# A change to a kernel

A Trainium2 kernel in raw Bass. Each change is traced through the code before it is run; then its result is given, and at the end why.

## The inputs

From the reference program:

~~~python
D_MODEL = 1024
BATCH = 1
SEQ = 512
DEPTH = 1
CHUNK = 64
Q_BLOCK = 128
FOX_HEADS = 8
FOX_HEAD_DIM = 64
FOX_WIDTH = FOX_HEADS * FOX_HEAD_DIM
DIFF_HEADS = 4
DIFF_HEAD_DIM = 64
DIFF_V_DIM = 2 * DIFF_HEAD_DIM
DIFF_WIDTH = DIFF_HEADS * DIFF_V_DIM
N_BRANCH = 2
IN_COLS = 3 * FOX_WIDTH + FOX_HEADS + 3 * DIFF_WIDTH + N_BRANCH * D_MODEL
N_GROUPS = 4
EXPERTS_PER_GROUP = 8
N_EXPERTS = N_GROUPS * EXPERTS_PER_GROUP
TOP_K_EXPERT = 2
D_EXPERT = D_MODEL // 2
MOE_BLOCK = 128
EPS = 1e-6
MIX_WIDTH = D_MODEL
NSA_WIDTH = MIX_WIDTH // 2
NSA_HEAD_DIM = 64
NSA_HEADS = NSA_WIDTH // NSA_HEAD_DIM
NSA_KV_HEADS = 2
NSA_GROUP = NSA_HEADS // NSA_KV_HEADS
NSA_KV_WIDTH = NSA_KV_HEADS * NSA_HEAD_DIM
CMP_STRIDE = 16
CMP_BLOCK = 2 * CMP_STRIDE
CMP_HIDDEN = 4 * NSA_HEAD_DIM
SEL_BLOCK = 64
N_SELECT = 16
WINDOW = 512
FORCED_SCORE = 1.0e4
MLSTM_WIDTH = MIX_WIDTH - NSA_WIDTH
MLSTM_HEADS = 4
MLSTM_V_DIM = MLSTM_WIDTH // MLSTM_HEADS
MLSTM_QK_DIM = MLSTM_V_DIM // 2
def setup_inputs(seed=0):
    out = dict(first_inputs(seed))
    for name, value in second_inputs(seed + 1).items():
        if name != "x":
            out[name + "_2"] = value
    return out
def setup_inputs(seed=0):
    import zlib
    import numpy as np
    out = dict(_drawn_inputs(seed))
    spreads = {}
    factors = {'lam_q1': 8.0,
     'g_subln': 2.99,
     'b_group': 6.534,
     'b_expert': 4.48,
     'g_final': 3.643,
     'cmp_pos_k_2': 64.0,
     'cmp_pos_v_2': 7.589,
     'conv_b_2': 6.98,
     'mlstm_norm_2': 3.799,
     'mix_norm_post_2': 3.595,
     'xattn_norm_pre_2': 4.37,
     'mem_norm_2': 2.757,
     'xattn_norm_post_2': 16.22,
     'ffn_norm_pre_2': 12.398,
     'ffn_norm_post_2': 24.637}
    for name, (base, spread) in spreads.items():
        noise = np.random.default_rng([zlib.crc32(name.encode()), seed]).standard_normal(out[name].shape)
        drawn = base * np.exp(spread * noise) if base else spread * noise
        out[name] = __import__('jax').numpy.asarray(drawn.astype(out[name].dtype))
    for name, factor in factors.items():
        out[name] = (out[name] * factor).astype(out[name].dtype)
    return out
~~~

## The kernel

This version passes the check below. Parts that the changes do not touch are left out, as marked.

~~~python
from contextlib import ExitStack
from itertools import chain
import numpy as np
import concourse.bass as bass
from concourse import mybir
F32 = mybir.dt.float32
FR = mybir.dt.float32r
U32 = mybir.dt.uint32
ALU = mybir.AluOpType
ACT = mybir.ActivationFunctionType
AX = mybir.AxisListType.X
# ... lines 12 to 18 stand in the diff
KC = 4096
NA = 12352
PCOL = {}
# ... lines 22 to 26 left out
        PCOL[name] = (at, at + n)
        at += n
    return at
NPAR = param_layout()
# ... lines 31 to 43 left out
class Signals:
# ... lines 45 to 50 left out
    def sem(self, name):
        if name not in self.sems:
            self.sems[name] = self.ctx.enter_context(self.nc.semaphore(name.replace(" ", "_")))
        return self.sems[name]
    def of(self, eng):
        def done(name, *events, by=1):
# ... lines 57 to 60 left out
            return self.sem(name), by
# ... lines 62 to 79 left out
    def ends(self, stage):
        return [("end", stage, e) for e in ("pe", "ve", "se", "ge") if ("end", stage, e) in self.table]
def build(nc, io):
    with ExitStack() as ctx:
        S = Signals(nc, ctx)
        def sb(name, cols, parts=128, dt=F32):
            return ctx.enter_context(nc.sbuf_tensor(name, [parts, cols], dt))
# ... lines 87 to 91 left out
        ring0 = sb("ring0", 2 * KC)
        arena, arena_r = both("arena", KC + NA)
        Sf, Sr = both("split", 8192)
        Hf, Hr = both("h", 8192)
        OT, OTr = both("ot", 4096)
        junk = sb("junk", 2048)
        con = sb("con", NCON)
        par = sb("par", NPAR)
# ... lines 100 to 102 left out
        idx = sb("idx", 64, dt=U32)
        eidu = sb("eidu", NEX + 1, dt=U32)
        idxx = sb("idxx", 2 * NEX, dt=U32)
        PS = [ctx.enter_context(nc.psum_tensor(f"ps{i}", [128, 512], F32)) for i in range(8)]
        smat = [0]
        def small(n):
# ... lines 109 to 118 left out
        def carve(at, n):
            assert at + n <= NA, (at, n)
            return arena[:, KC + at:KC + at + n]
# ... lines 122 to 124 left out
        def thirds(ap, k):
            return ap.rearrange("p (k n) -> p k n", k=k)
        ident, ones = C("ident"), C("ones")
# ... lines 128 to 131 left out
        sw_hi, sw_lo = OTr[:, 3072:3360], OTr[:, 3360:3648]
        halves = [junk[:, 0:1024], junk[:, 1024:2048]]
# ... lines 134 to 144 stand in the diff
        def dense(job, name, c0, n, kc=8, k0=0, mode="F", group=None):
            e = len(entries)
# ... lines 147 to 155 left out
            src = io[name][k0 * 128:(k0 + kc) * 128, c0:c0 + n].rearrange("(k p) n -> p k n", p=128)
# ... lines 157 to 164 left out
        for h in range(2):
            dense(f"wo{h}", "w_o", 512 * h, 512, mode="T", group="g")
# ... lines 167 to 176 stand in the diff
        dense("cs", W2, 512, 512, group="n")
        dense("wn", W2, 1024, 256, group="n")
# ... lines 179 to 192 left out
        for c in range(6):
            n = 512 if c < 5 else 256
            dense(f"fg{c}", "w_gate_up_2", 512 * c, n, group="u")
# ... lines 196 to 202 stand in the diff
                more_first = len(place)
                place += extra_places
            if c == jobs["w1"][31]:
                lent_away = True
            if c == og_entry:
                lent_away, lent_back = False, len(place)
                place.append(2)
            if len(place) < len(entries) and not (place[c] in extra_places and len(place) >= moe_end) \
# ... lines 211 to 216 stand in the diff
            e, ks, cs, _, _ = pieces[p]
            kc, n = ks.stop - ks.start, cs.stop - cs.start
# ... lines 219 to 232 left out
        rows = carve(10240, 1024)
# ... lines 234 to 241 left out
        def carve_r(at, n):
            return arena_r[:, KC + at:KC + at + n]
# ... lines 244 to 271 left out
        w36, b36 = carve(7168, 288), carve(7456, 36)
        R = [7500]
# ... lines 274 to 280 left out
        def Cr(name):
            a, b = DCOL[name]
# ... lines 283 to 292 stand in the diff
        m1, m2, p32, ed = v3(1), v3(1), v3(32), v3(1)
        O8, e8, W8, rk8, q8 = v3(32, 8), v3(1, 8), v3(1, 8), v3(1, 8), v3(32, 8)
        O1, O2, wa, wb = O8[:, 0:4, :], O8[:, 4:8, :], W8[:, 0:4, :], W8[:, 4:8, :]
        Cn, Ck5 = v3(32, 5), v3(32, 5)
        Ck, cnt = Ck5[:, 0:4, :], Ck5[:, 4, :]
        B8 = rt(8 * 64).rearrange("p (t w n) -> p t w n", t=8, w=2)
        R8 = v3(CAP, 8)
        ex, t32, exs, cin = rt(32), rt(32), rt(32), rt(32)
        eid = rt(NEX + 1)
# ... lines 302 to 307 stand in the diff
            return ap[:, 0:n].rearrange("p (o n) -> p o n", o=1).broadcast_to([128, m, n])
# ... lines 309 to 359 left out
        def program(live):
# ... lines 361 to 364 left out
            def take(*key, hold=False, banks=None):
                banks = banks or pool[0]
                n = turn.get(banks, 0)
                while banks[n % len(banks)] in held:
                    n += 1
                turn[banks] = n + 1
                b = banks[n % len(banks)]
                if holder[b] is not None:
                    for w in pe_at(("free",) + holder[b]):
                        te.wait_ge(*w)
                holder[b], where[key] = key, b
                if hold:
                    held.add(b)
                return PS[b]
            def give(*key):
                held.discard(where[key])
            def bank(*key):
                return PS[where[key]]
            def mm(out, lhsT, rhs, start, stop):
                return te.matmul(out, lhsT, rhs, start=start, stop=stop)
            def mm3(out, lhsT, rhs, start, stop):
                (ah, al), (bh, bl) = lhsT, rhs
                mm(out, ah, bh, start, False)
                mm(out, ah, bl, False, False)
                return mm(out, al, bh, False, stop)
            own = [0, 0]
            def vstep(ins, *events):
                own[0] += 1
                ins.then_inc(*ve_done("vector step", ("vstep", own[0]), *events))
                for w in ve_at(("vstep", own[0])):
                    ve.wait_ge(*w)
# ... lines 396 to 410 left out
            def sp_load(e):
                view, src = entries[e]
                sp.dma_start(view(SLOT[place[e]]), src).then_inc(
                    *sp_done(f"weights in place {place[e]}", ("load", e), by=16))
# ... lines 415 to 496 left out
            def go(beats, n):
                for _ in range(n):
                    next(beats, None)
            def go_on(beats):
                for _ in beats:
                    pass
# ... lines 503 to 590 left out
                    it.then_inc(*pe_done("tiles turned", ("turned", nm, t, half)))
# ... lines 592 to 629 left out
                        *ve_done("tiles gained", ("gained", nm, t, half), ("free", "norm", nm, t, half)))
# ... lines 631 to 643 left out
            def se_small(src, n, name):
                se.copy(sw_hi[:, 0:n], src).then_inc(*se_done("small weights high", ("small high", name)))
            def ve_small(src, n, name):
                for w in ve_at(("small high", name)):
                    ve.wait_ge(*w)
                ve.tensor_tensor(sw_lo[:, 0:n], src, sw_hi[:, 0:n].bitcast(F32), ALU.subtract).then_inc(
                    *ve_done("small weights low", ("small", name)))
# ... lines 651 to 1058 left out
            def se_fox():
# ... lines 1060 to 1063 left out
                for part, u in steps(32, 2, 3, True):
# ... lines 1065 to 1076 left out
                    elif part == "E" and i == 3 and h % 4 == 3:
                        for w in se_at(("mixed", "ft", u)):
                            se.wait_ge(*w)
                        se.copy(fqT[:, h // 2, :], bank("fo", h // 2)[:, :]).then_inc(
# ... lines 1081 to 1137 left out
            def ge_gates():
# ... lines 1139 to 1142 left out
                for half in range(2):
                    for c in range(4 * half, 4 * half + 4):
                        for w in ge_at(("branch", "a", half, c % 4), ("branch", "b", half, c % 4)):
                            ge.wait_ge(*w)
                        ge.tensor_tensor(gaT[:, c, :], gaT[:, c, :], gbT[:, c, :], ALU.add).then_inc(
# ... lines 1148 to 1160 left out
            def ve_wo():
                for half in range(2):
                    def add(t):
# ... lines 1164 to 1166 left out
                        ve.tensor_tensor(xs, xs, bank(f"wo{half}", t)[:, :], ALU.add).then_inc(
# ... lines 1168 to 1170 left out
            def sp_first():
# ... lines 1172 to 1176 left out
                for t in range(4):
                    sp.dma_start(X3[:, t, :], io["x"][128 * t:128 * t + 128, :]).then_inc(
                        *sp_done(f"x tile {t}", ("x back", t), by=16))
                sp.dma_start(rc, io["rcon"]).then_inc(*sp_done("routing constants", ("rc",), by=16))
# ... lines 1181 to 1186 stand in the diff
                if task[0] == "flip" and task[2]:
                    t = task[1]
                    return ([t - 1] if t else []) + ([3] if t == 3 else [])
                return []
            def pe_router():
                for task in norm_tasks(4):
                    pe_norm("g_moe", *task)
                    for t in logits_after(task):
                        ps = take("logits", t)
                        for w in pe_at(("small", "36"), ("normlow", "g_moe", t, 0), ("normlow", "g_moe", t, 1)):
# ... lines 1197 to 1203 stand in the diff
                for w in pe_at(("rc",), ("Cn",)):
                    te.wait_ge(*w)
# ... lines 1206 to 1208 left out
                it.then_inc(*pe_done("ranks", ("ranks",)))
# ... lines 1210 to 1212 left out
                for n in range(8):
                    it = mm(ps[0:CAP, 0:64], R8[:, n, :], B8[:, n, :, :], n == 0, n == 7)
                it.then_inc(*pe_done("ranks", ("idx sum",)))
# ... lines 1216 to 1228 stand in the diff
            def ge_router():
                for w in ge_at(*S.ends("wo")):
                    ge.wait_ge(*w)
                for i in range(2):
                    ge.memset(XG[i], 0.0).then_inc(*ge_done("gather places cleared", ("cleared", i)))
# ... lines 1234 to 1236 left out
            def ve_onehot(dst, src, mx, n, mn):
# ... lines 1238 to 1240 left out
                vstep(ve.tensor_reduce(mn, dst, AX, ALU.min))
                vstep(ve.tensor_tensor(dst, io_b, mn.broadcast_to([128, 4, n]), ALU.is_equal))
# ... lines 1243 to 1249 stand in the diff
                        for w in ve_at(("logits", t)):
                            ve.wait_ge(*w)
                        vstep(ve.tensor_tensor(L[:, t, :], bank("logits", t)[:, 0:36], b36, ALU.add),
                              ("free", "logits", t))
# ... lines 1254 to 1286 left out
                vstep(ve.tensor_copy(Ck5, bank("ranks")[:, 0:160].rearrange("p (t n) -> p t n", t=5)),
                      ("free", "ranks"))
# ... lines 1289 to 1295 left out
                vstep(ve.tensor_scalar(idx[0:CAP, :], bank("idx")[0:CAP, 0:64], 8192.0, None, ALU.add),
                      ("idx",), ("free", "idx"))
            def sp_router():
                for t in range(4):
                    for w in sp_at(("normed", "g_moe", t)):
# ... lines 1301 to 1310 stand in the diff
                ge.indirect_dma_start(out=XG[b % 2][0:CAP, :], out_offset=None, in_=hd,
# ... lines 1312 to 1318 stand in the diff
                        te.wait_ge(*w)
                    for k in range(4):
                        kk = 4 * half + k
# ... lines 1322 to 1328 stand in the diff
                    gain = par[:, ga + 4 * half:ga + 4 * half + 4].rearrange("p (k o) -> p k o", o=1)\
                        .broadcast_to([128, 4, CAP])
                    for w in ve_at(("xt", b, half), *after):
                        ve.wait_ge(*w)
# ... lines 1333 to 1339 stand in the diff
                    for s in pe_at(("xd", b, 0), ("xd", b, 1), ready[w]):
                        te.wait_ge(*s)
                    for c in range(4):
                        for k in range(8):
# ... lines 1344 to 1362 stand in the diff
                    for s in pe_at(("hid", b), ready):
                        te.wait_ge(*s)
                    for k in range(4):
# ... lines 1366 to 1377 stand in the diff
                    *ve_done(f"{sig}vector copies", ("y", b, 1), ("free", "down", b, 1)))
            def ge_scatter(b, sig):
                for w in ge_at(("y", b, 0), ("y", b, 1)):
                    ge.wait_ge(*w)
                ge.indirect_dma_start(out=yd, out_offset=bass.IndirectOffsetOnAxis(ap=places(b, 1), axis=0),
                                      in_=YO[b % 2][0:CAP, :], in_offset=None, bounds_check=1023,
                                      oob_is_err=False).then_inc(
# ... lines 1385 to 1478 stand in the diff
                for b in range(32):
                    sp_used(entry_of(b, 0), entry_of(b, 1))
# ... lines 1481 to 1487 stand in the diff
                    eng.wait_ge(*w)
# ... lines 1489 to 1497 left out
            def xtake(*key):
# ... lines 1499 to 1503 left out
                xheld[b], where[key] = key, b
# ... lines 1505 to 1526 stand in the diff
                def body(b):
                    ge_gather(b, "x ", [("xt", b - 2, 1)] if b > 33 else [])
                    ge_scatter(b, "x ")
                    if b == NBLK - 1:
                        for w in ge_at(("out", b - 1), ("out", b)):
                            ge.wait_ge(*w)
                        ge.memset(XG[0][0:1, 0:1], 0.0).then_inc(*ge_done("x rows all out", ("xall",)))
                    S.close("ge", f"x {b - 32}")
                extra(ge, ge_at, body)
            def sp_extra():
                def body(b):
                    for w in range(3):
# ... lines 1539 to 1544 left out
                        src = io[name][bass.ds(e, 1), :, :] if live else io[name][0:1, :, :]
                        sp.dma_start(XW[w], src.rearrange("e (k p) n -> p (e k) n", p=128)).then_inc(
                            *sp_done(f"x weights {w}", ("xload", b, w), by=16))
                extra(sp, sp_at, body)
            def sp_combine():
                for w in sp_at(*S.ends("experts"), *EXPERTS_DONE):
                    sp.wait_ge(*w)
                sp.dma_start(gfin, io["g_final"].partition_broadcast(128)).then_inc(
# ... lines 1553 to 1597 left out
            def pe_X(job, kinds, base):
                c0 = base
                for p in jobs[job]:
                    hi, lo = piece(p)
                    for c in range(2):
                        ms = slice(128 * c, 128 * c + 128)
                        for t in range(4 if kinds[c0 + c - base] == "T" else 1):
# ... lines 1605 to 1616 left out
                            it.then_inc(*pe_done("products", ("prod X", c0 + c, t), *used))
                    c0 += 2
            def split_evac(at, eng, done, g, c, key, dst, src):
# ... lines 1620 to 1622 left out
                it.then_inc(*done("vector copies" if g == 0 else "scalar copies", (key, g), ("free", "X", c, 0)))
            def X_evacs(eng, at, done, lead, g):
# ... lines 1625 to 1629 left out
                for c, kdst, vdst in ((2, kS, vS), (4, kW, vW)):
# ... lines 1631 to 1634 left out
                    for t in range(g, 4, 2):
# ... lines 1636 to 1639 left out
                        it.then_inc(*done("vector copies" if g == 0 else "scalar copies", (f"values{c}", t),
# ... lines 1641 to 2546 left out
        S.table, S.live = S.fresh, True
# ... lines 2548 to 2601 left out
    par = np.concatenate([
        cols(g["g_mix"]), cols(g["b_gate"]), cols(g["g_subln"]), cols(g["g_moe"]), cols(g["mix_norm_pre_2"]),
        cols(g["xattn_norm_pre_2"]), cols(g["mem_norm_2"]), cols(g["ffn_norm_pre_2"]), cols(g["mlstm_norm_2"]),
        cols(g["conv_b_2"]), cw, cols(g["cmp_pos_k_2"]), cols(g["cmp_pos_v_2"]), rows(g["b_fgate"]), rows(gb2[0]),
        rows(gb2[1])], 1)
    w2 = g["w_in_2"][0]
# ... lines 2608 to 2625 left out
def kernel(**inputs):
# ... lines 2627 to 2629 left out
    arrays, io = {}, {}
    for name, a in host_arrays(inputs).items():
        arrays[f"in_{name}"] = a
        io[name] = nc.dram_tensor(f"in_{name}", a.shape, mybir.dt.from_np(a.dtype), kind="ExternalInput").ap()
    io["out"] = nc.dram_tensor("out_0", (512, 1024), F32, kind="ExternalOutput").ap()
    io["hd"] = nc.dram_tensor("hd", (512, 1024), F32, kind="Internal").ap()
    io["yd"] = nc.dram_tensor("yd", (1024, 1024), F32, kind="Internal").ap()
    io["vd"] = nc.dram_tensor("vd", (8, 128, 1024), F32, kind="Internal").ap()
# ... lines 2638 to 2640 left out
~~~

## The check

Each version is built for the chip and then run in the instruction-level simulator with its race detector on. The run must end, and the outputs must be finite and agree with the reference within bounds. A version can fail by a data race, a semaphore race, a deadlock, NaN or inf, wrong values, a read of memory that it has not written, or a refusal by the build. The simulator fills memory that was never written with NaN and refuses most reads of bytes that still belong to an earlier tile. The race detector takes semaphore waits and drains, with what follows from them, as order. Queue order serves between TensorE's matmuls and transposes, except in the row-tile case below; on another engine it does not order a compute instruction's write after an earlier compute instruction's read, whatever the distance. It also counts as data races, when nothing orders them, two engines on one PSUM bank and 32-partition quadrant, reads included; two matmuls from different row tiles of one tiling mode into one bank and quadrant; and two Pool instructions in which different Q7 cores both read or both write the same 16 partitions, the cores being counted from each operand's start partition. A wait on an engine's compute instruction covers its earlier compute instructions. Most reads of SBUF or PSUM bytes last written under another tensor's name are refused, padding included.

## Change 1, to the kernel above

~~~diff
--- before.py
+++ after.py
@@ -12,7 +12,7 @@
 NEG = -1.0e30
 EPS = 1e-6
 LAM_INIT = 0.8 - 0.6
-CAP = 80
+CAP = 64
 NEX = 1024 // (CAP + 1)
 NLIM = -(-512 // CAP) - 1
 NBLK = 32 + NEX
@@ -134,11 +134,13 @@
         TQ = [tq[:, 0:512], tq[:, 512:1024]]
         CELL = [cells[:, 8 * i:8 * i + 8] for i in range(8)]
         PIECE = [(Sr[:, 4096 * i:4096 * i + 2048], Sr[:, 4096 * i + 2048:4096 * i + 4096]) for i in range(2)]
-        SLOT = [ring0[:, 0:KC], ring0[:, KC:2 * KC], arena[:, 0:KC], Sf[:, 0:KC], Sf[:, KC:2 * KC],
-                Hf[:, 0:KC], Hf[:, KC:2 * KC]]
+        SLOT = [ring0[:, 0:KC], ring0[:, KC:2 * KC], arena[:, 0:KC], OT[:, 0:KC]]
+        EPIECE = PIECE + [(Hr[:, 4096 * i:4096 * i + 2048], Hr[:, 4096 * i + 2048:4096 * i + 4096]) for i in range(2)]
         entries, pieces, jobs = [], [], {}
         def kview(kc, n):
             return lambda ap: ap[:, 0:kc * n].rearrange("p (k n) -> p k n", k=kc)
+        def flat(ap):
+            return ap[:, 0:KC]
         def entry(name, view, src):
             jobs.setdefault(name, []).append(len(entries))
             entries.append((view, src))
@@ -167,10 +169,10 @@
         moe_begin = len(entries)
         for b in range(32):
             for n in ("w1", "w3"):
-                entry(n, kview(8, 512), io[n][b].rearrange("(k p) n -> p k n", p=128))
+                entry(n, flat, io[n][b].rearrange("(p k) n -> p (k n)", k=8))
             if b:
-                entry("w2", kview(4, 1024), io["w2"][b - 1].rearrange("(k p) n -> p k n", p=128))
-        entry("w2", kview(4, 1024), io["w2"][31].rearrange("(k p) n -> p k n", p=128))
+                entry("w2", flat, io["w2"][b - 1].rearrange("(p k) n -> p (k n)", k=4))
+        entry("w2", flat, io["w2"][31].rearrange("(p k) n -> p (k n)", k=4))
         moe_end = len(entries)
         W2 = "w_in_2"
         dense("nq", W2, 0, 512, group="n")
@@ -196,7 +198,7 @@
             dense(f"fu{c}", "w_gate_up_2", 2816 + 512 * c, n, group="u")
         for c in range(6):
             dense(f"fd{c}", "w_down_2", 0, 1024, kc=4 if c < 5 else 2, k0=4 * c, mode="T", group="u")
-        place, follows, extra_places = [0, 1, 2], {}, range(3, 7)
+        place, follows, extra_places = [0, 1, 2], {}, range(3, 4)
         lent_away = False
         for c in range(len(entries)):
             if c == moe_begin:
@@ -211,6 +213,11 @@
                     and not (place[c] == 2 and lent_away):
                 follows[c] = len(place)
                 place.append(place[c])
+        expert_pieces = []
+        for b in range(33):
+            expert_pieces += [(w, b, m) for w in range(2) for m in range(2)] if b < 32 else []
+            expert_pieces += [(2, b - 1, m) for m in range(2)] if b else []
+        piece_at = {p: q for q, p in enumerate(expert_pieces)}
         def loaded(e):
             return entries[e][0](SLOT[place[e]])
         def piece(p):
@@ -283,10 +290,19 @@
             return rc[:, a:b]
         hd, yd = io["hd"], io["yd"]
         XG = [carve(1024 * i, 1024) for i in range(2)]
-        XT = [carve(2048 + 768 * i, 768) for i in range(2)]
-        HID = [carve(3584 + 384 * i, 384) for i in range(2)]
-        HDT = [carve(4352 + 384 * i, 384) for i in range(2)]
-        YO = [carve(5120 + 1024 * i, 1024) for i in range(2)]
+        YO = halves
+        xt_f = thirds(carve(2048, 512), 8)
+        XT2 = [thirds(carve_r(2560 + 1024 * i, 1024), 8) for i in range(2)]
+        GP, UP = [carve(4608 + 512 * i, 512) for i in range(2)], carve(5632, 512)
+        gate_h, hid_f = carve(6144, 256), carve(6400, 256)
+        hid2 = (carve_r(6656, 256), carve_r(6912, 256))
+        sw36 = (carve_r(10800, 288), carve_r(11100, 288))
+        fold = carve(11400, 64)
+        gain_moe = sb("gain_moe", 8)[:, :]
+        XT = [carve(2048 + 512 * i, 512) for i in range(2)]
+        HID = [carve(3584 + 256 * i, 256) for i in range(2)]
+        HDT = [carve(4352 + 256 * i, 256) for i in range(2)]
+        XSLOT = [Sf[:, 0:KC], Sf[:, KC:2 * KC], Hf[:, 0:KC]]
         L = rt(144).rearrange("p (t n) -> p t n", t=4)
         gm, ohg, gx, gs, gw, mg = v3(1), v3(4), v3(4), v3(1), v3(1), v3(1)
         pen, e32 = v3(4), v3(32)
@@ -302,6 +318,7 @@
         xs8, bb8, tb8, t8, rr8 = (v3(1, 8) for _ in range(5))
         OX = v3(NEX, 8)
         BX = rt(8 * 2 * NEX).rearrange("p (t w n) -> p t w n", t=8, w=2)
+        assert R[0] <= 10800
         iota, iotam = Cr("iota"), Cr("iotam")
         vals = [Cr(n).rearrange("p (t o) -> p t o", o=1) for n in ("val1", "val2")]
         def row_of(ap, n, m):
@@ -1181,6 +1198,13 @@
                 sp.dma_start(w36, io["w36"]).then_inc(*sp_done("router weights", ("w36",), by=16))
                 sp.dma_start(b36, io["b36"].partition_broadcast(128)).then_inc(
                     *sp_done("router biases", ("b36",), by=16))
+                for e in range(more_first, more_first + len(extra_places)):
+                    sp_load(e)
+                for c in range(8):
+                    a, _ = PCOL["g_moe"]
+                    src = bass.AP(io["par"].tensor, io["par"].offset + a + c, [[8 * NPAR, 16], [NPAR, 8]])
+                    sp.dma_start(gain_moe[16 * c:16 * c + 16, :], src, allow_slow_non_contiguous=True).then_inc(
+                        *sp_done("expert gains", ("gain_moe",), by=16))
                 sp_used_jobs("wo0", "wo1")
             XADD = [("xadd", t) for t in range(4)]
             def logits_after(task):
@@ -1197,7 +1221,7 @@
                             te.wait_ge(*w)
                         for k in range(8):
                             it = mm3(ps[:, 0:36], [a[:, k, 128 * t:128 * t + 128] for a in H2],
-                                     [a[:, 36 * k:36 * k + 36] for a in (sw_hi, sw_lo)], k == 0, k == 7)
+                                     [a[:, 36 * k:36 * k + 36] for a in sw36], k == 0, k == 7)
                         it.then_inc(*pe_done("products", ("logits", t)))
                 S.close("pe", "router")
                 ps = take("ranks")
@@ -1216,13 +1240,15 @@
             def se_router():
                 for w in se_at(("w36",), *XADD, *S.ends("wo")):
                     se.wait_ge(*w)
-                se_small(w36, 288, "36")
+                se.copy(sw36[0], w36).then_inc(*se_done("small weights high", ("small high", "36")))
                 for task in norm_tasks(4):
                     se_norm("g_moe", X3, 4, H2, *task)
                 S.close("se", "router")
                 for w in se_at(("gx",)):
                     se.wait_ge(*w)
                 se.activation(gx, gx, ACT.Exp).then_inc(*se_done("powers", ("gx exp",)))
+                se_ehigh(0)
+                se_ehigh(1)
                 for w in se_at(("ed",)):
                     se.wait_ge(*w)
                 se.activation(ed, ed, ACT.Exp).then_inc(*se_done("powers", ("ed exp",)))
@@ -1243,7 +1269,12 @@
             def ve_router():
                 for w in ve_at(*S.ends("wo"), ("w36",), ("b36",)):
                     ve.wait_ge(*w)
-                ve_small(w36, 288, "36")
+                for w in ve_at(("small high", "36")):
+                    ve.wait_ge(*w)
+                ve.tensor_tensor(sw36[1], w36, sw36[0].bitcast(F32), ALU.subtract).then_inc(
+                    *ve_done("small weights low", ("small", "36")))
+                ve.tensor_tensor(fold, ident[:, 0:64], ident[:, 64:128], ALU.add).then_inc(
+                    *ve_done("folding matrix", ("fold matrix",)))
                 for task in norm_tasks(4):
                     ve_norm("g_moe", X3, 4, H2, *task, stored="stored")
                     for t in logits_after(task):
@@ -1301,10 +1332,6 @@
                         sp.wait_ge(*w)
                     sp.dma_start(hd[128 * t:128 * t + 128, :], halves[t % 2]).then_inc(
                         *sp_done(f"rows stored {t}", ("stored", t), by=16))
-                for w in sp_at(*S.ends("router")):
-                    sp.wait_ge(*w)
-                for e in range(more_first, more_first + len(extra_places)):
-                    sp_load(e)
             def ge_gather(b, x_sem, after):
                 for w in ge_at(*after):
                     ge.wait_ge(*w)
@@ -1312,7 +1339,7 @@
                                       in_offset=bass.IndirectOffsetOnAxis(ap=places(b, 0), axis=0),
                                       bounds_check=511, oob_is_err=False).then_inc(
                     *ge_done(f"{x_sem}rows in place {b % 2}", ("rows", b), by=16))
-            def pe_rows(b, take_, sig):
+            def x_pe_rows(b, take_, sig):
                 for half in range(2):
                     ps = take_("xt", b, half)
                     for w in pe_at(("rows", b)):
@@ -1322,7 +1349,7 @@
                         it = te.transpose(ps[:, CAP * k:CAP * k + CAP], XG[b % 2][0:CAP, 128 * kk:128 * kk + 128],
                                           ident[0:CAP, 0:CAP])
                     it.then_inc(*pe_done(f"{sig}rows turned", ("xt", b, half)))
-            def ve_rows(b, sig, after):
+            def x_ve_rows(b, sig, after):
                 ga = PCOL["g_moe"][0]
                 xt = thirds(XT[b % 2][:, 0:8 * CAP], 8)
                 for half in range(2):
@@ -1333,7 +1360,7 @@
                     ve.tensor_tensor(xt[:, 4 * half:4 * half + 4, :], thirds(bank("xt", b, half)[:, 0:4 * CAP], 4),
                                      gain, ALU.mult).then_inc(
                         *ve_done(f"{sig}rows gained", ("xd", b, half), ("free", "xt", b, half)))
-            def pe_up(b, take_, sig, W, ready, used):
+            def x_pe_up(b, take_, sig, W, ready, used):
                 xt = thirds(XT[b % 2][:, 0:8 * CAP], 8)
                 for w in range(2):
                     ps = take_("up", b, w)
@@ -1344,19 +1371,19 @@
                             it = mm(ps[:, c * CAP:(c + 1) * CAP], W[w][:, k, 128 * c:128 * c + 128], xt[:, k, :],
                                     k == 0, k == 7)
                     it.then_inc(*pe_done(f"{sig}expert products", ("up", b, w), used[w]))
-            def se_up(b, sig, after):
+            def x_se_up(b, sig, after):
                 m = 4 * CAP
                 for w in se_at(("up", b, 0), *after):
                     se.wait_ge(*w)
                 se.activation(HID[b % 2][:, 0:m], bank("up", b, 0)[:, 0:m], ACT.Silu).then_inc(
                     *se_done(f"{sig}gates", ("silu", b), ("free", "up", b, 0)))
-            def ve_up(b, sig, after):
+            def x_ve_up(b, sig, after):
                 m = 4 * CAP
                 for w in ve_at(("silu", b), ("up", b, 1), *after):
                     ve.wait_ge(*w)
                 ve.tensor_tensor(HDT[b % 2][:, 0:m], HID[b % 2][:, 0:m], bank("up", b, 1)[:, 0:m], ALU.mult).then_inc(
                     *ve_done(f"{sig}hidden", ("hid", b), ("free", "up", b, 1)))
-            def pe_down(b, take_, sig, W, ready, used):
+            def x_pe_down(b, take_, sig, W, ready, used):
                 h = HDT[b % 2]
                 for half in range(2):
                     ps = take_("down", b, half)
@@ -1366,12 +1393,12 @@
                         it = mm(ps[0:CAP, :], h[:, k * CAP:(k + 1) * CAP], W[:, k, 512 * half:512 * half + 512],
                                 k == 0, k == 3)
                     it.then_inc(*pe_done(f"{sig}expert rows", ("down", b, half), *([used] if half else [])))
-            def se_down(b, sig, after):
+            def x_se_down(b, sig, after):
                 for w in se_at(("down", b, 0), *after):
                     se.wait_ge(*w)
                 se.copy(YO[b % 2][0:CAP, 0:512], bank("down", b, 0)[0:CAP, :]).then_inc(
                     *se_done(f"{sig}scalar copies", ("y", b, 0), ("free", "down", b, 0)))
-            def ve_down(b, sig, after):
+            def x_ve_down(b, sig, after):
                 for w in ve_at(("down", b, 1), *after):
                     ve.wait_ge(*w)
                 ve.tensor_copy(YO[b % 2][0:CAP, 512:1024], bank("down", b, 1)[0:CAP, :]).then_inc(
@@ -1385,94 +1412,232 @@
                     *ge_done(f"{sig}rows out {b % 2}", ("out", b), by=16))
             def entry_of(b, w):
                 return jobs[("w1", "w3", "w2")[w]][b]
+            def halves_of(w, m):
+                return slice(2048 * m, 2048 * m + 2048)
+            def epiece(w, b, m):
+                k, n = (2, 1024) if w == 2 else (4, 512)
+                return [thirds(a, k) for a in EPIECE[piece_at[w, b, m] % 4]]
+            def low_by_pool(q):
+                w, _, m = expert_pieces[q]
+                return q < 2 or (w == 2 and m == 1)
+            def se_ehigh(q):
+                if q >= len(expert_pieces):
+                    return
+                w, b, m = expert_pieces[q]
+                e = entry_of(b, w)
+                first = S.ends("wo") if q < 2 else [("logits", 3)]
+                for s in se_at(("load", e), *([("epiece used", q - 4)] if q > 3 else first)):
+                    se.wait_ge(*s)
+                se.copy(EPIECE[q % 4][0], loaded(e)[:, halves_of(w, m)]).then_inc(
+                    *se_done("expert weights high", ("ehigh", q)))
+            def ve_elow(q):
+                if q >= len(expert_pieces) or low_by_pool(q):
+                    return
+                w, b, m = expert_pieces[q]
+                e, (hi, lo) = entry_of(b, w), EPIECE[q % 4]
+                for s in ve_at(("ehigh", q)):
+                    ve.wait_ge(*s)
+                ve.tensor_tensor(lo, loaded(e)[:, halves_of(w, m)], hi.bitcast(F32), ALU.subtract).then_inc(
+                    *ve_done("expert weights low", ("elow", q), ("entry used", e)))
+            def ge_elow(q):
+                if q >= len(expert_pieces) or not low_by_pool(q):
+                    return
+                w, b, m = expert_pieces[q]
+                e, (hi, lo) = entry_of(b, w), EPIECE[q % 4]
+                for s in ge_at(("ehigh", q)):
+                    ge.wait_ge(*s)
+                ge.tensor_tensor(lo, loaded(e)[:, halves_of(w, m)], hi.bitcast(F32), ALU.subtract).then_inc(
+                    *ge_done("expert weights low by pool", ("elow", q), ("entry used", e)))
+            def pe_rows(b):
+                ps = take("ert", b)
+                for w in pe_at(("rows", b)):
+                    te.wait_ge(*w)
+                for k in range(8):
+                    it = te.transpose(ps[:, CAP * k:CAP * k + CAP], XG[b % 2][0:CAP, k:1024:8], ident[0:CAP, 0:CAP])
+                it.then_inc(*pe_done("rows turned", ("ert", b)))
+            def ve_rows(b):
+                gain = gain_moe.rearrange("p (k o) -> p k o", o=1).broadcast_to([128, 8, CAP])
+                for w in ve_at(("ert", b), ("gain_moe",), *([("xlow", b - 1)] if b else [])):
+                    ve.wait_ge(*w)
+                ve.tensor_tensor(xt_f, thirds(bank("ert", b)[:, :], 8), gain, ALU.mult).then_inc(
+                    *ve_done("rows gained", ("xgain", b), ("free", "ert", b)))
+                hi = XT2[b % 2][:, :, 0:CAP]
+                for w in ve_at(("xhigh", b)):
+                    ve.wait_ge(*w)
+                ve.tensor_tensor(XT2[b % 2][:, :, CAP:2 * CAP], xt_f, hi.bitcast(F32), ALU.subtract).then_inc(
+                    *ve_done("rows low", ("xlow", b)))
+            def se_rows(b):
+                for w in se_at(("xgain", b), *([("up", b - 2, 1)] if b > 1 else [])):
+                    se.wait_ge(*w)
+                se.copy(XT2[b % 2][:, :, 0:CAP], xt_f).then_inc(*se_done("rows high", ("xhigh", b)))
+            def pe_up(b, w):
+                ps = take("up", b, w)
+                for s in pe_at(("xlow", b)):
+                    te.wait_ge(*s)
+                for m in range(2):
+                    q = piece_at[w, b, m]
+                    hi, lo = epiece(w, b, m)
+                    for s in pe_at(("elow", q)):
+                        te.wait_ge(*s)
+                    for k in range(4):
+                        x = XT2[b % 2][:, 4 * m + k, :]
+                        mm(ps[:, :], x, hi[:, k, :], m == k == 0, False)
+                        it = mm(ps[:, :], x, lo[:, k, :], False, m == 1 and k == 3)
+                    it.then_inc(*pe_done("expert products", ("epiece used", q), *([("up", b, w)] if m else [])))
+            def pe_fold(b):
+                ps = take("fold", b)
+                for s in pe_at(("g", b), ("u", b), ("fold matrix",)):
+                    te.wait_ge(*s)
+                for n, src in enumerate((GP[b % 2], UP)):
+                    for k in range(4):
+                        it = mm(ps[:, 256 * n + CAP * k:256 * n + CAP * k + CAP], src[:, k:512:4], fold, True, True)
+                it.then_inc(*pe_done("hidden turned", ("fold", b)))
+            def se_gate_rows(b):
+                for w in se_at(("up", b, 0), *([("fold", b - 2)] if b > 1 else [])):
+                    se.wait_ge(*w)
+                se.copy(GP[b % 2], bank("up", b, 0)[:, :]).then_inc(
+                    *se_done("gate rows", ("g", b), ("free", "up", b, 0)))
+            def ve_up_rows(b):
+                for w in ve_at(("up", b, 1), *([("fold", b - 1)] if b else [])):
+                    ve.wait_ge(*w)
+                ve.tensor_copy(UP, bank("up", b, 1)[:, :]).then_inc(*ve_done("up rows", ("u", b), ("free", "up", b, 1)))
+            def se_hidden(b):
+                for w in se_at(("fold", b), *([("hid", b - 1)] if b else [])):
+                    se.wait_ge(*w)
+                se.activation(gate_h, bank("fold", b)[:, 0:256], ACT.Silu).then_inc(*se_done("gates", ("silu", b)))
+                for w in se_at(("hid", b), *([("down", b - 1, 1)] if b else [])):
+                    se.wait_ge(*w)
+                se.copy(hid2[0], hid_f).then_inc(*se_done("hidden high", ("hhigh", b)))
+            def ve_hidden(b):
+                for w in ve_at(("silu", b), ("fold", b), *([("hlow", b - 1)] if b else [])):
+                    ve.wait_ge(*w)
+                ve.tensor_tensor(hid_f, gate_h, bank("fold", b)[:, 256:512], ALU.mult).then_inc(
+                    *ve_done("hidden", ("hid", b), ("free", "fold", b)))
+                for w in ve_at(("hhigh", b)):
+                    ve.wait_ge(*w)
+                ve.tensor_tensor(hid2[1], hid_f, hid2[0].bitcast(F32), ALU.subtract).then_inc(
+                    *ve_done("hidden low", ("hlow", b)))
+            def pe_down(b):
+                ps = [take("down", b, half) for half in range(2)]
+                for s in pe_at(("hlow", b)):
+                    te.wait_ge(*s)
+                for m in range(2):
+                    q = piece_at[2, b, m]
+                    hi, lo = epiece(2, b, m)
+                    for s in pe_at(("elow", q)):
+                        te.wait_ge(*s)
+                    for half in range(2):
+                        hs = slice(512 * half, 512 * half + 512)
+                        for k in range(2):
+                            h = [a[:, CAP * (2 * m + k):CAP * (2 * m + k) + CAP] for a in hid2]
+                            it = mm3(ps[half][0:CAP, :], h, (hi[:, k, hs], lo[:, k, hs]), m == k == 0, m == k == 1)
+                        used = [("epiece used", q)] if half else []
+                        if m:
+                            it.then_inc(*pe_done("expert products", ("down", b, half), *used))
+                        elif half:
+                            it.then_inc(*pe_done("expert products", *used))
+            def se_down(b):
+                for w in se_at(("down", b, 0), *([("out", b - 2)] if b > 1 else [])):
+                    se.wait_ge(*w)
+                se.copy(YO[b % 2][0:CAP, 0:512], bank("down", b, 0)[0:CAP, :]).then_inc(
+                    *se_done("scalar copies", ("y", b, 0), ("free", "down", b, 0)))
+            def ve_down(b):
+                for w in ve_at(("down", b, 1), *([("out", b - 2)] if b > 1 else [])):
+                    ve.wait_ge(*w)
+                ve.tensor_copy(YO[b % 2][0:CAP, 512:1024], bank("down", b, 1)[0:CAP, :]).then_inc(
+                    *ve_done("vector copies", ("y", b, 1), ("free", "down", b, 1)))
             def pe_experts():
-                pe_rows(0, take, "")
-                for b in range(32):
-                    if b == 16:
-                        ps = take("extra idx")
-                        for w in pe_at(("BX",)):
-                            te.wait_ge(*w)
-                        for n in range(8):
-                            it = mm(ps[0:CAP, 0:2 * NEX], R8[:, n, :], BX[:, n, :, :], n == 0, n == 7)
-                        it.then_inc(*pe_done("ranks", ("extra sum",)))
-                    es = [entry_of(b, w) for w in range(2)]
-                    pe_up(b, take, "", [loaded(e) for e in es], [("load", e) for e in es],
-                          [("entry used", e) for e in es])
-                    if b + 1 < 32:
-                        pe_rows(b + 1, take, "")
+                pe_rows(0)
+                for b in range(33):
+                    if b < 32:
+                        pe_up(b, 0)
                     if b:
-                        e = entry_of(b - 1, 2)
-                        pe_down(b - 1, take, "", loaded(e), ("load", e), ("entry used", e))
-                e = entry_of(31, 2)
-                pe_down(31, take, "", loaded(e), ("load", e), ("entry used", e))
+                        pe_fold(b - 1)
+                    if b < 31:
+                        pe_rows(b + 1)
+                    if b < 32:
+                        pe_up(b, 1)
+                    if b:
+                        pe_down(b - 1)
+                ps = take("extra idx")
+                for w in pe_at(("BX",)):
+                    te.wait_ge(*w)
+                for n in range(8):
+                    it = mm(ps[0:CAP, 0:2 * NEX], R8[:, n, :], BX[:, n, :, :], n == 0, n == 7)
+                it.then_inc(*pe_done("ranks", ("extra sum",)))
                 S.close("pe", "experts")
             def ve_experts():
-                ve_rows(0, "", [])
-                for b in range(32):
-                    if b == 16:
-                        ve_extra_places()
-                    ve_up(b, "", [("down", b - 2, 1)] if b > 1 else [])
-                    if b + 1 < 32:
-                        ve_rows(b + 1, "", [("up", b - 1, 1)] if b else [])
+                places_ = ve_extra_places()
+                ve_elow(2)
+                ve_rows(0)
+                ve_elow(3)
+                q = 4
+                for b in range(33):
+                    if b < 32:
+                        ve_elow(q)
+                        ve_elow(q + 1)
+                        q += 2
                     if b:
-                        ve_down(b - 1, "", [("out", b - 3)] if b > 2 else [])
-                ve_down(31, "", [("out", 29)])
+                        ve_hidden(b - 1)
+                    if b < 31:
+                        ve_rows(b + 1)
+                    if b < 32:
+                        ve_elow(q)
+                        ve_up_rows(b)
+                        ve_elow(q + 1)
+                        q += 2
+                    if b:
+                        ve_elow(q)
+                        ve_down(b - 1)
+                        ve_elow(q + 1)
+                        q += 2
+                    if 2 <= b < 22:
+                        go(places_, 1)
+                go_on(places_)
                 S.close("ve", "experts")
-            def ve_extra_places():
-                vstep(ve.tensor_scalar(ex, cnt, CAP + 0.5, None, ALU.is_ge))
-                for m in range(2, NLIM + 1):
-                    vstep(ve.tensor_scalar(t32, cnt, CAP * m + 0.5, None, ALU.is_ge))
-                    vstep(ve.tensor_tensor(ex, ex, t32, ALU.add))
-                vstep(ve.memset(t32, 0.0))
-                vstep(ve.tensor_tensor_scan(cin, ex, t32, 0.0, ALU.add, ALU.add))
-                vstep(ve.tensor_tensor(exs, cin, ex, ALU.subtract))
-                for j in range(NEX):
-                    vstep(ve.tensor_scalar(t32, cin, j + 0.5, None, ALU.is_lt))
-                    vstep(ve.tensor_reduce(eid[:, j:j + 1], t32, AX, ALU.add))
-                vstep(ve.tensor_scalar(eid[:, 0:NEX], eid[:, 0:NEX], 31.0, None, ALU.min))
-                vstep(ve.tensor_copy(eid[:, NEX:NEX + 1], cin[:, 31:32]))
-                vstep(ve.tensor_copy(eidu[:, :], eid))
-                exb = exs.rearrange("p (o n) -> p o n", o=1).broadcast_to([128, 8, 32])
-                vstep(ve.tensor_tensor(q8, O8, exb, ALU.mult))
-                vstep(ve.tensor_reduce(xs8, q8, AX, ALU.add))
-                vstep(ve.tensor_scalar(bb8, rk8, CAP - 0.5, None, ALU.is_ge))
-                vstep(ve.tensor_copy(tb8, bb8))
-                for m in range(2, NLIM + 1):
-                    vstep(ve.tensor_scalar(t8, rk8, CAP * m - 0.5, None, ALU.is_ge))
-                    vstep(ve.tensor_tensor(bb8, bb8, t8, ALU.add))
-                vstep(ve.tensor_scalar(rr8, bb8, -float(CAP), None, ALU.mult))
-                vstep(ve.tensor_tensor(rr8, rr8, rk8, ALU.add))
-                vstep(ve.tensor_tensor(bb8, bb8, xs8, ALU.add))
-                vstep(ve.tensor_tensor(bb8, bb8, tb8, ALU.mult))
-                vstep(ve.tensor_scalar(bb8, bb8, -1.0, None, ALU.add))
-                for w in ve_at(("idx sum",)):
-                    ve.wait_ge(*w)
-                vstep(ve.tensor_tensor(R8, row_of(iota, CAP, 8), rr8.broadcast_to([128, 8, CAP]), ALU.is_equal))
-                vstep(ve.tensor_tensor(OX, row_of(iota, NEX, 8), bb8.broadcast_to([128, 8, NEX]), ALU.is_equal))
-                ve.tensor_tensor(BX[:, :, 0, :], OX, vals[0].broadcast_to([128, 8, NEX]), ALU.mult)
-                vstep(ve.tensor_tensor(BX[:, :, 1, :], OX, vals[1].broadcast_to([128, 8, NEX]), ALU.mult), ("BX",))
-                for w in ve_at(("extra sum",)):
-                    ve.wait_ge(*w)
-                vstep(ve.tensor_scalar(idxx[0:CAP, :], bank("extra idx")[0:CAP, 0:2 * NEX], 8192.0, None, ALU.add),
-                      ("extra idx",), ("free", "extra idx"))
             def se_experts():
-                for b in range(32):
-                    se_up(b, "", [("hid", b - 2)] if b > 1 else [])
+                se_ehigh(2)
+                se_ehigh(3)
+                se_rows(0)
+                q = 4
+                for b in range(33):
+                    if b < 32:
+                        se_ehigh(q)
+                        se_ehigh(q + 1)
+                        q += 2
                     if b:
-                        se_down(b - 1, "", [("out", b - 3)] if b > 2 else [])
-                se_down(31, "", [("out", 29)])
+                        se_hidden(b - 1)
+                    if b < 32:
+                        se_gate_rows(b)
+                    if b < 31:
+                        se_rows(b + 1)
+                    if b < 32:
+                        se_ehigh(q)
+                        se_ehigh(q + 1)
+                        q += 2
+                    if b:
+                        se_ehigh(q)
+                        se_down(b - 1)
+                        se_ehigh(q + 1)
+                        q += 2
                 S.close("se", "experts")
             def ge_experts():
+                ge_elow(0)
+                ge_elow(1)
                 for w in ge_at(("idx",), *[("stored", t) for t in range(4)], ("cleared", 0), ("cleared", 1)):
                     ge.wait_ge(*w)
                 ge_gather(0, "", [])
                 ge_gather(1, "", [])
-                for b in range(32):
-                    if b + 2 < 32:
-                        ge_gather(b + 2, "", [("xt", b, 1)])
+                q = 4
+                for b in range(33):
+                    if b < 30:
+                        ge_gather(b + 2, "", [("ert", b)])
+                    n = 2 * (b > 0) + 4 * (b < 32)
+                    for p in range(q, q + n):
+                        ge_elow(p)
+                    q += n
                     if b:
                         ge_scatter(b - 1, "")
-                ge_scatter(31, "")
                 for w in ge_at(("out", 30), ("out", 31)):
                     ge.wait_ge(*w)
             def sp_experts():
@@ -1481,7 +1646,50 @@
                     if b:
                         sp_used(entry_of(b - 1, 2))
                 sp_used(entry_of(31, 2))
-            XW = [kview(8, 512)(SLOT[3]), kview(8, 512)(SLOT[4]), kview(4, 1024)(SLOT[5])]
+            def ve_extra_places():
+                vstep(ve.tensor_scalar(ex, cnt, CAP + 0.5, None, ALU.is_ge))
+                for m in range(2, NLIM + 1):
+                    vstep(ve.tensor_scalar(t32, cnt, CAP * m + 0.5, None, ALU.is_ge))
+                    vstep(ve.tensor_tensor(ex, ex, t32, ALU.add))
+                yield True
+                vstep(ve.memset(t32, 0.0))
+                vstep(ve.tensor_tensor_scan(cin, ex, t32, 0.0, ALU.add, ALU.add))
+                vstep(ve.tensor_tensor(exs, cin, ex, ALU.subtract))
+                for j in range(NEX):
+                    vstep(ve.tensor_scalar(t32, cin, j + 0.5, None, ALU.is_lt))
+                    vstep(ve.tensor_reduce(eid[:, j:j + 1], t32, AX, ALU.add))
+                    yield True
+                vstep(ve.tensor_scalar(eid[:, 0:NEX], eid[:, 0:NEX], 31.0, None, ALU.min))
+                vstep(ve.tensor_copy(eid[:, NEX:NEX + 1], cin[:, 31:32]))
+                vstep(ve.tensor_copy(eidu[:, :], eid))
+                yield True
+                exb = exs.rearrange("p (o n) -> p o n", o=1).broadcast_to([128, 8, 32])
+                vstep(ve.tensor_tensor(q8, O8, exb, ALU.mult))
+                vstep(ve.tensor_reduce(xs8, q8, AX, ALU.add))
+                vstep(ve.tensor_scalar(bb8, rk8, CAP - 0.5, None, ALU.is_ge))
+                vstep(ve.tensor_copy(tb8, bb8))
+                yield True
+                for m in range(2, NLIM + 1):
+                    vstep(ve.tensor_scalar(t8, rk8, CAP * m - 0.5, None, ALU.is_ge))
+                    vstep(ve.tensor_tensor(bb8, bb8, t8, ALU.add))
+                yield True
+                vstep(ve.tensor_scalar(rr8, bb8, -float(CAP), None, ALU.mult))
+                vstep(ve.tensor_tensor(rr8, rr8, rk8, ALU.add))
+                vstep(ve.tensor_tensor(bb8, bb8, xs8, ALU.add))
+                vstep(ve.tensor_tensor(bb8, bb8, tb8, ALU.mult))
+                vstep(ve.tensor_scalar(bb8, bb8, -1.0, None, ALU.add))
+                for w in ve_at(("idx sum",)):
+                    ve.wait_ge(*w)
+                vstep(ve.tensor_tensor(R8, row_of(iota, CAP, 8), rr8.broadcast_to([128, 8, CAP]), ALU.is_equal))
+                vstep(ve.tensor_tensor(OX, row_of(iota, NEX, 8), bb8.broadcast_to([128, 8, NEX]), ALU.is_equal))
+                ve.tensor_tensor(BX[:, :, 0, :], OX, vals[0].broadcast_to([128, 8, NEX]), ALU.mult)
+                vstep(ve.tensor_tensor(BX[:, :, 1, :], OX, vals[1].broadcast_to([128, 8, NEX]), ALU.mult), ("BX",))
+                yield True
+                for w in ve_at(("extra sum",)):
+                    ve.wait_ge(*w)
+                vstep(ve.tensor_scalar(idxx[0:CAP, :], bank("extra idx")[0:CAP, 0:2 * NEX], 8192.0, None, ALU.add),
+                      ("extra idx",), ("free", "extra idx"))
+            XW = [kview(8, 512)(XSLOT[0]), kview(8, 512)(XSLOT[1]), kview(4, 1024)(XSLOT[2])]
             EXPERTS_DONE = [("out", 30), ("out", 31), ("extra idx",)]
             def extra(eng, at, body):
                 for w in at(*S.ends("experts"), *EXPERTS_DONE):
@@ -1505,22 +1713,22 @@
                 return PS[b]
             def pe_extra():
                 def body(b):
-                    pe_rows(b, xtake, "x ")
-                    pe_up(b, xtake, "x ", XW, [("xload", b, 0), ("xload", b, 1)], [("xused", b, 0), ("xused", b, 1)])
-                    pe_down(b, xtake, "x ", XW[2], ("xload", b, 2), ("xused", b, 2))
+                    x_pe_rows(b, xtake, "x ")
+                    x_pe_up(b, xtake, "x ", XW, [("xload", b, 0), ("xload", b, 1)], [("xused", b, 0), ("xused", b, 1)])
+                    x_pe_down(b, xtake, "x ", XW[2], ("xload", b, 2), ("xused", b, 2))
                     S.close("pe", f"x {b - 32}")
                 extra(te, pe_at, body)
             def ve_extra():
                 def body(b):
-                    ve_rows(b, "x ", [])
-                    ve_up(b, "x ", [])
-                    ve_down(b, "x ", [("out", b - 2)] if b > 33 else [])
+                    x_ve_rows(b, "x ", [])
+                    x_ve_up(b, "x ", [])
+                    x_ve_down(b, "x ", [("out", b - 2)] if b > 33 else [])
                     S.close("ve", f"x {b - 32}")
                 extra(ve, ve_at, body)
             def se_extra():
                 def body(b):
-                    se_up(b, "x ", [("hid", b - 2)] if b > 33 else [])
-                    se_down(b, "x ", [("out", b - 2)] if b > 33 else [])
+                    x_se_up(b, "x ", [("hid", b - 2)] if b > 33 else [])
+                    x_se_down(b, "x ", [("out", b - 2)] if b > 33 else [])
                     S.close("se", f"x {b - 32}")
                 extra(se, se_at, body)
             def ge_extra():
~~~

### Trace

**Step 1, hunks in order.**
- `CAP` 80 to 64. `NEX`, `NLIM`, `NBLK` and every shape built on them follow.
- `SLOT` shrinks to four places, the fourth being `OT[:, 0:KC]`. `EPIECE` adds two pairs from `Hr` to `PIECE`. `flat` is new.
- Expert entries load as "(p k) n -> p (k n)". `extra_places` becomes `range(3, 4)`. `expert_pieces` and `piece_at` are new.
- `YO` moves to `junk`. Arena carves are new, as are `gain_moe`, `fold`, `sw36`, `XSLOT` and an assert on `R[0]`.
- `sp_first` loads the extra place and `gain_moe`. The router weights move to `sw36`. `se_router` starts two pieces, and `ve_router` builds `fold`.
- `sp_router` loses its wait and loads. The old expert functions get an `x_` prefix. New per-engine expert loops arrive, and `ve_extra_places` becomes a generator.

**Step 2, counts from CAP.** `NEX` = 1024 // 65 = 15. `NLIM` = 8 - 1 = 7. Could more than 15 overflow blocks be needed? Each needs at least 65 rows behind it within one expert, and there are 1024 assignments, so 15 suffices. An expert with 512 rows needs 7 extra blocks. The row views fit: 8·64 = 512 for `XT`, and 4·64 = 256 for `HID`.

**Step 3, carves.** `xt_f` is 2048–2560, `XT2` 2560–4608, `GP` 4608–5632, `UP` 5632–6144, `gate_h` to 6400, `hid_f` to 6656, `hid2` to 7168. `w36` starts at 7168. `sw36` covers 10800–11088 and 11100–11388, and `fold` 11400–11464, under `NA` = 12352. `assert R[0] <= 10800` guards the router temporaries; its sum depends on unseen lines. `gain_moe` adds 32 bytes per partition.

**Step 4, weight layout.** A w1 entry puts row 8p+k on partition p. Piece m holds k = 4m..4m+3, viewed `thirds(a, 4)`, each [128, 512]. `pe_rows` transposes `XG[..., k:1024:8]`, so partition p gets feature 8p+k, and `pe_up` pairs `XT2[:, 4 * m + k, :]` with it.

The gain: partition 16c+j, column k reads `par` row 8j+k, column a+c. `cols` presumably stores element 128c+p at row p, column c, which gives 128c+8j+k = 8(16c+j)+k. This matches the rows.

**Step 5, the fold.** `x` holds 64 high and 64 low columns, so output rows 0–63 carry the high part and 64–127 the low. `fold` is two stacked identities, so `lhsT = src[:, k:512:4]` gives hidden column 4p+k, summed over both parts. w2 has row 4p+k on partition p, and `pe_down` uses block 2m+k. Correct. Eight matmuls with start true share a bank, but each is a complete group; the Trainium skill's PSUM page says `first_mm` clears bits, not data.

**Step 6, piece recycling.** Pieces 0–3 are w1, w1, w3, w3 of b0; 4–7 belong to b1; 8, 9 are w2 of b0; 10–13 belong to b2. `se_ehigh(4)` waits "epiece used" 0, sent by `pe_up(0, 0)` after both hi and lo. The lo writer waits `ehigh`, so it inherits that order.

Can pieces 2 and 3 overwrite `H2` while the logits read it? They wait `("logits", 3)`. Pieces 0 and 1 wait `S.ends("wo")`, which covers the last `PIECE` matmuls there.

**Step 7, the two readers of an entry.** w2 has m=0 on Vector and m=1 on Pool, and both send `("entry used", e)`. Would the second registration hide the first? `split_evac` already sends `("free", "X", c, 0)` from Vector and Scalar alike, and the reader needs both, which points to a table keeping both; its lines are left out. The eight `gain_moe` DMAs share one semaphore; the total 128 is the sound wait, and whether the table takes the largest per semaphore is also unprinted.

**Step 8, engine orders.**
- PE: rows 0, up(0,0), rows 1, up(0,1); up(1,0), fold 0, rows 2, up(1,1), down 0.
- SE at b=0: ehigh 4, 5 (after up(0,0)), gate rows 0, rows 1, ehigh 6, 7 (after up(0,1)).
- VE at b=0: elow 4, 5, rows 1, elow 6, up rows 0, elow 7.
- At b=1 SE does ehigh 8, 9, hidden 0, gate rows 1, rows 2, ehigh 10, 11, 12, down 0, ehigh 13. Piece 12 waits piece 8's use in down 0, which needs `hlow` 0 and elow 8, 9; all come earlier.

Pool at b=1 waits ert 1, then piece 9, then scatters 0. No cycle. At b=32 PE does fold 31 and down 31; high piece numbers return at once, since 192 pieces exist.

**Step 9, PSUM banks.** Each middle trip takes up, fold, ert, up, down, down. With eight banks, down(0,0) reuses ert 0's, and up(3,0) reuses down(0,0)'s, freed by `se_down(0)` in trip 1. In the fold bank Scalar reads before Vector through `("silu", b)`, and only Vector frees it.

**Step 10, buffer reuse.** `xt_f` waits `xlow` b-1, which follows `xhigh` b-1. `XT2` waits up(b-2,1). `GP` waits fold b-2, `UP` fold b-1. `gate_h` waits hid b-1, `hid_f` waits hlow b-1, `hid2` waits down(b-1,1). `YO` waits out b-2; its first use follows the hd stores through the gathers. `XG` refills after ert. Nothing open.

**Step 11, extra places.** The generator yields 1 + 15 + 4 = 20 times, and trips 2..21 advance it 20 times, so "BX" is sent. PE's extra product follows its loop, and `go_on` then waits "extra sum". The extra blocks start after `S.ends("experts")` and the last outs, so `XSLOT` over `Sf` and `Hf` is free.

**Step 12, the early load.** `sp_first` now loads w3[1] into `OT`, where the removed code waited for the router's end. The router no longer touches `OT`, since `sw36` left it. Does the wo stage still read it? The lines at the head of `sp_first` and the readers of `OT` are left out, so this remains unproved. `H2` and `gaT` look like the later operands, which would leave `OT` idle.

**Step 13, weighing.** No printed line shows a fault. The riskiest new access is the `Hr` piece write, closed by `("logits", 3)`; the early load into `OT` is the main remaining risk, as a data race. A pass is forecast.

Verdict before the run: it passes the check (chance of passing: 73 in 100).

### Result

The version passed the check. It also gave the right result on a Trainium2 chip.

## Why change 1 passed

A near version deadlocked:

~~~text
DeadlockException: Deadlock detected!
simulate(): machine quiescent with 9 timeline(s) still parked — deadlock:
  Core 0: DVE waits for PE, PE waits for DVE.
  The program has branches, so an instruction said to be still to come may never run.
  Core 0: DVE is stuck at I-13212 (TensorScalarPtr, kernel.py:1690): ranks (Sem107) is 2 and must be >= 3. PE I-5228 (Matmult, kernel.py:401) would add 1, but comes 667 instructions after I-4468, where PE is stuck.
[cut]
~~~

From that version to this one:

~~~diff
--- before.py
+++ after.py
@@ -1592,5 +1592,5 @@
                         ve_elow(q + 1)
                         q += 2
-                    if 2 <= b < 30:
+                    if 2 <= b < 22:
                         go(places_, 1)
                 go_on(places_)
~~~

The easiest break is the new generator `ve_extra_places`. Its tail waits for `("extra sum",)`, but `pe_experts` sends that only after its whole loop, and the loop itself needs Vector results. The generator must therefore stay parked at its last `yield True` until Vector's loop ends.

With `NEX` = 15 there are 1 + 15 + 4 = 20 yields. `if 2 <= b < 22:` gives exactly 20 advances: "BX" goes out in trip 21 and the tail is left to `go_on(places_)`, after Vector's last trip.

With `2 <= b < 30` a 21st advance comes in trip 22 and runs into the tail. The message fits: DVE sits at a TensorScalarPtr, the `idxx` operation, with "ranks" at 2 and needing 3. The three increments are "ranks", "idx sum" and "extra sum". The PE Matmult that would add the third comes 667 instructions after where PE is stuck. PE's own wait is cut from the message; likely it is `("hlow", 22)` in `pe_down(22)`, because `ve_hidden(22)` belongs to Vector's trip 23.

The rule comes from the code and the message: each engine issues its waits in program order, and here each stood before the other's signal.

The trace in hindsight. Step 11 decided it, counting 20 yields against trips 2..21.

Step 2 is false in "Each needs at least 65 rows behind it": an expert with 129 rows has two overflow blocks. In general k blocks of one expert need 64k + 1 rows, so 16 blocks would need more than 1024 and 15 still suffices.

Step 13 ranked the `Hr` write and the `OT` load as riskiest, while the near version broke at the generator.

Steps 3, 4, 7, 9 and 12 rested partly on left-out lines: the router temporaries' sum, `cols`, the event table, the bank pool and the readers of `OT`. The pass shows no failure from these in the checked run, and the chip result was right. No run on inputs that fill all 15 overflow blocks is shown.

To carry over. When work is turned into a generator advanced inside an engine's loop, count its yields against the advances, and check that a tail waiting on another engine's post-loop signal cannot be entered before the loop ends.
